# A change to a kernel

A Trainium2 kernel in Tile. Each change is traced through the code before it is run; then its result is given, and at the end why.

## The inputs

From the reference program:

~~~python
D_MODEL = 1024
BATCH = 1
SEQ = 1024
DEPTH = 1
DEC_BATCH = 8
DEC_SEQ = 4
PAST_LEN = 4096
PAGE_SIZE = 128
N_META = 16
HEAD_DIM = 64
N_ATTN_HEADS = 8
N_KV_HEADS = 2
GQA_REP = N_ATTN_HEADS // N_KV_HEADS
ATTN_WIDTH = N_ATTN_HEADS * HEAD_DIM
KV_WIDTH = N_KV_HEADS * HEAD_DIM
WINDOW = 128
BLOCK = 128
ROPE_THETA = 500000.0
ROPE_DIM = HEAD_DIM // 4
N_SSM_HEADS = 8
SSM_HEAD_DIM = 64
SSM_WIDTH = N_SSM_HEADS * SSM_HEAD_DIM
SSM_GROUPS = 2
D_STATE = 128
CONV_W = 4
CONV_DIM = SSM_WIDTH + 2 * SSM_GROUPS * D_STATE
CHUNK = 128
MIX_WIDTH = ATTN_WIDTH + SSM_WIDTH
D_IN_PROJ = ATTN_WIDTH + 2 * KV_WIDTH + SSM_WIDTH + CONV_DIM + N_SSM_HEADS
D_FF = 4 * D_MODEL
EPS = 1e-6
kernel_name = 'hymba_swa_sink_ssd_decoder_step'
_drawn_inputs = setup_inputs
def setup_inputs(seed: int = 0) -> dict:
    key = jax.random.key(seed)
    ks = jax.random.split(key, 24)
    f32 = jnp.float32
    nrm = lambda k, shape, s=1.0: (jax.random.normal(k, shape, f32) * s).astype(f32)
    cache_w = min(WINDOW, PAST_LEN)
    dt0 = jnp.exp(jax.random.uniform(ks[12], (DEPTH, N_SSM_HEADS), f32) * (np.log(0.1) - np.log(0.001)) + np.log(0.001))
    return {
        'x_prompt': nrm(ks[0], (BATCH, SEQ, D_MODEL)),
        'x_sample': nrm(ks[1], (DEC_BATCH, DEC_SEQ, D_MODEL)),
        'cache_k': nrm(ks[2], (DEPTH, DEC_BATCH, cache_w, N_KV_HEADS, HEAD_DIM)),
        'cache_v': nrm(ks[3], (DEPTH, DEC_BATCH, cache_w, N_KV_HEADS, HEAD_DIM)),
        'state_conv': nrm(ks[4], (DEPTH, DEC_BATCH, CONV_W - 1, CONV_DIM)),
        'state_ssm': nrm(ks[5], (DEPTH, DEC_BATCH, N_SSM_HEADS, SSM_HEAD_DIM, D_STATE), 0.5),
        'meta_tokens': nrm(ks[6], (N_META, D_MODEL)),
        'norm1_g': 1.0 + nrm(ks[7], (DEPTH, D_MODEL), 0.02),
        'w_in': nrm(ks[8], (DEPTH, D_MODEL, D_IN_PROJ), D_MODEL ** -0.5),
        'attn_sinks': nrm(ks[9], (DEPTH, N_ATTN_HEADS), 0.5),
        'attn_out_g': 1.0 + nrm(ks[10], (DEPTH, ATTN_WIDTH), 0.02),
        'conv_w': nrm(ks[11], (DEPTH, CONV_W, CONV_DIM), CONV_W ** -0.5),
        'conv_b': nrm(ks[13], (DEPTH, CONV_DIM), 0.02),
        'dt_bias': dt0 + jnp.log(-jnp.expm1(-dt0)),
        'a_log': jnp.log(jax.random.uniform(ks[14], (DEPTH, N_SSM_HEADS), f32, 1.0, 16.0)),
        'd_skip': 1.0 + nrm(ks[15], (DEPTH, N_SSM_HEADS), 0.1),
        'ssm_out_g': 1.0 + nrm(ks[16], (DEPTH, SSM_WIDTH), 0.02),
        'w_out': nrm(ks[17], (DEPTH, MIX_WIDTH, D_MODEL), MIX_WIDTH ** -0.5),
        'norm2_g': 1.0 + nrm(ks[18], (DEPTH, D_MODEL), 0.02),
        'w_up': nrm(ks[19], (DEPTH, D_MODEL, D_FF), D_MODEL ** -0.5),
        'w_down': nrm(ks[20], (DEPTH, D_FF, D_MODEL), D_FF ** -0.5),
        'norm_f_g': 1.0 + nrm(ks[21], (D_MODEL,), 0.02),
    }
def setup_inputs(seed=0):
    import zlib
    import numpy as np
    out = dict(_drawn_inputs(seed))
    spreads = {}
    factors = {'attn_sinks': 8.0,
     'attn_out_g': 5.097,
     'd_skip': 3.242,
     'ssm_out_g': 5.224,
     'norm2_g': 3.814,
     'norm_f_g': 2.755}
    for name, (base, spread) in spreads.items():
        noise = np.random.default_rng([zlib.crc32(name.encode()), seed]).standard_normal(out[name].shape)
        drawn = base * np.exp(spread * noise) if base else spread * noise
        out[name] = __import__('jax').numpy.asarray(drawn.astype(out[name].dtype))
    for name, factor in factors.items():
        out[name] = (out[name] * factor).astype(out[name].dtype)
    return out
~~~

## The kernel

This version passes the check below. Parts that the changes do not touch are left out, as marked.

~~~python
from contextlib import ExitStack
import numpy as np
import concourse.bass as bass
import concourse.tile as tile
from concourse import mybir
from concourse._compat import with_exitstack
F32 = mybir.dt.float32
F32R = mybir.dt.float32r
AF = mybir.ActivationFunctionType
ALU = mybir.AluOpType
PSUM = bass.MemoryType.PSUM
D = 1024
DFF = 4096
NSAMP, NMETA, SEQ = 32, 16, 1024
T = NSAMP + NMETA + SEQ
T0 = NSAMP + NMETA
NT = 9
# ... lines 18 to 21 left out
TOK = [(0, T0)] + [(T0 + 128 * (i - 1), 128) for i in range(1, NT)]
# ... lines 23 to 25 left out
TOKM = [(0, NSAMP)] + [(NSAMP + 128 * (i - 1), 128) for i in range(1, NT)]
# ... lines 27 to 34 left out
def _consts():
# ... lines 36 to 40 left out
    def put(name, a):
        a = np.asarray(a, np.float32)
        full = np.zeros((128, a.shape[1]), np.float32)
        full[:a.shape[0]] = a
        cols[name] = (at[0], at[0] + a.shape[1])
        at[0] += a.shape[1]
        parts.append(full)
    put("ident", np.eye(128))
    put("tri", (p <= f))
    blk = np.zeros((48, 48))
    for b in range(8):
        blk[4 * b:4 * b + 4, 4 * b:4 * b + 4] = 1
# ... lines 53 to 77 stand in the diff
    inv = (500000.0 ** (-np.arange(8) / 8.0)).astype(np.float32)
    ang = (pos[None, :] * inv[:, None]).astype(np.float32).astype(np.float64)
    cos, sin = np.ones((128, T)), np.zeros((128, T))
    for g in range(2):
        for half in range(2):
            rows = slice(64 * g + 8 * half, 64 * g + 8 * half + 8)
            cos[rows], sin[rows] = np.cos(ang), np.sin(ang) * (1 if half else -1)
    put("cos", cos)
    put("sin", sin)
    attn = at[0]
    prev, cur = np.where(f > p, 0.0, NEG), np.where(f <= p, 0.0, NEG)
    put("mask", np.concatenate([prev, cur, prev], axis=1))
# ... lines 90 to 92 left out
    put("mask1", np.concatenate([m1, cur], axis=1))
# ... lines 94 to 99 left out
    put("maskS", ms.transpose(1, 0, 2).reshape(128, 320))
    cols["resident"], cols["rope_"], cols["attn_"] = (0, resident), (attn - 2 * T, attn), (attn, at[0])
    return np.concatenate(parts, axis=1), cols
CONSTS, CCOL = _consts()
_V = [("g1", 8), ("g2", 8), ("ga", 4), ("gs", 4), ("cw", 32), ("cb", 8), ("gf", 8), ("dsk", 4), ("sink", 1), ("hv", 24)]
VCOL = {n: sum(w for _, w in _V[:i]) for i, (n, _) in enumerate(_V)}
NV = sum(w for _, w in _V)
def _pack(x_prompt, x_sample, cache_k, cache_v, state_conv, state_ssm, meta_tokens, norm1_g, w_in, attn_sinks,
          attn_out_g, conv_w, conv_b, dt_bias, a_log, d_skip, ssm_out_g, w_out, norm2_g, w_up, w_down, norm_f_g):
    blocks = lambda a: a.reshape(-1, 128, a.shape[1]).transpose(1, 0, 2)
    cols = lambda v: v.reshape(-1, 128).T
    x = np.concatenate([x_sample.reshape(NSAMP, D), meta_tokens, x_prompt[0]])
    xm = np.concatenate([x_sample.reshape(NSAMP, D), x_prompt[0]])
    gd = lambda v: v.reshape(2, 4, 64).transpose(0, 2, 1).reshape(128, 4)
    two = lambda v: np.repeat(v.reshape(4, 2).T, 64, axis=0)
    vec = [cols(norm1_g[0]), cols(norm2_g[0]), gd(attn_out_g[0]), cols(ssm_out_g[0]), cols(conv_w[0].reshape(-1)),
           cols(conv_b[0]), cols(norm_f_g), two(d_skip[0]), np.tile(np.repeat(attn_sinks[0], 4), 4)[:, None]]
    vec += [np.broadcast_to(v[0], (128, 8)) for v in (dt_bias, a_log, attn_sinks)]
    wo = w_out[0]
    wo_a = wo[:512].reshape(2, 4, 64, D).transpose(0, 2, 1, 3).reshape(128, 4, 8, 128)
    wo_s = wo[512:].reshape(4, 128, 8, 128).transpose(1, 0, 2, 3)
    st = state_ssm[0].reshape(8, 4, 128, 128)
    r = dict(
        xT=np.concatenate([blocks(x[a:a + w].T).reshape(128, -1) for a, w in CH], axis=1),
        xm=np.concatenate([blocks(xm[a:a + w].T).reshape(128, -1) for a, w in CM], axis=1),
# ... lines 125 to 128 left out
        wd=w_down[0].reshape(DFF // 128, 128, 2, 4, 128),
        ck=cache_k[0].transpose(2, 3, 0, 1).reshape(128, 8, 128),
        cv=cache_v[0].transpose(1, 0, 2, 3).reshape(128, 8, 128),
        sc=state_conv[0].reshape(24, 8, 128).transpose(2, 1, 0),
# ... lines 133 to 135 left out
        consts=CONSTS)
# ... lines 137 to 141 left out
def _unpack(o):
    y = np.concatenate([o['y'][:, 8 * a:8 * (a + w)].reshape(128, 8, w).transpose(2, 1, 0).reshape(w, D) for a, w in LASTQ])
    conv = o['cv_'].transpose(2, 1, 0).reshape(27, D)
    ks = np.concatenate([o['ko'], o['kn'].reshape(128, 8, 4)], axis=2)
    vs = np.concatenate([o['vo'].transpose(1, 0, 2), o['vn'].reshape(8, 4, 128)], axis=1)
    r = (y[NSAMP:].reshape(1, SEQ, D), y[:NSAMP].reshape(8, 4, D), o['kp'].T.reshape(1, 1, 128, 2, 64),
         o['vp'].reshape(1, 1, 128, 2, 64), conv[24:].reshape(1, 1, 3, D), o['hp'].T.reshape(1, 1, 8, 64, 128),
         ks.reshape(2, 64, 8, 128).transpose(2, 3, 0, 1)[None], vs.reshape(1, 8, 128, 2, 64),
         conv[:24].reshape(1, 8, 3, D), o['hsm'].transpose(2, 0, 1, 3).reshape(1, 8, 8, 64, 128))
    return tuple(np.ascontiguousarray(a) for a in r)
def f(ap):
    return ap.bitcast(F32)
@with_exitstack
def body(ctx: ExitStack, tc: tile.TileContext, xT, xm, win, wdt, wo, wu, wd, ck, cv, sc, st, sT, vec, consts,
         y, kp, vp, cv_, hp, ko, kn, vo, vn, hsm):
    nc = tc.nc
    PE, ACT, DVE, POOL, SP = nc.tensor, nc.scalar, nc.vector, nc.gpsimd, nc.sync
    vec_in, sc_in, st_in, sT_in = vec, sc, st, sT
    def pool(name, bufs=1, **kw):
        return tc.tile_pool(name=name, bufs=bufs, reuse_waits="tile", **kw)
    def mm(out, a, b, start, stop, on=False):
        PE.matmul(out, lhsT=a, rhs=b, start=start, stop=stop, skip_group_check=on)
    persist = ctx.enter_context(pool("persist"))
    wring = ctx.enter_context(pool("wring"))
    dram = ctx.enter_context(pool("dram", space=bass.MemoryType.DRAM))
# ... lines 167 to 171 left out
    def load_w(src, queue=SP, parts=1, eng=POOL, room=None):
# ... lines 173 to 192 left out
        SP.dma_start(out=raw, in_=wo[m, half])
        tag = "wlo" if m % 2 else "whi"
        hl = wring.tile([128, 2, 4, 128], F32R, name=tag, tag=tag, bufs=2)
        ACT.copy(out=hl[:, 0], in_=raw)
        eng.tensor_tensor(out=hl[:, 1], in0=raw, in1=f(hl[:, 0]), op=ALU.subtract)
        return hl[:, 0], hl[:, 1]
    class Ahead:
        def __init__(self, fns, n=1):
            self.fns, self.got, self.n = list(fns), [], n
        def more(self):
            if self.fns:
                self.got.append(self.fns.pop(0)())
        def next(self):
            while self.fns and len(self.got) <= self.n:
                self.more()
            return self.got.pop(0)
    def gemm(ps, w, act, k0=0):
        halves = isinstance(w[0], list)
        nk = 8 if halves else w[0].shape[1]
        for k in range(nk):
            for n, (a, b) in enumerate(((0, 0), (0, 1), (1, 0))):
                mm(ps, w[a][k // 4][:, k % 4, :] if halves else w[a][:, k, :], act[b][(k0 + k) // 4][:, (k0 + k) % 4, :], k == 0 and n == 0, k == nk - 1 and n == 2)
    def interleave(gemms, chains):
        gemms, chains, slot, live = iter(gemms), sorted(chains, key=lambda x: x[0]), 0, []
        more = True
        while more or live or chains:
            while chains and (chains[0][0] <= slot or not (more or live)):
                live.append(chains.pop(0)[1])
            live = [g for g in live if next(g, 1) is None]
            if more:
                more = next(gemms, 1) is None
            slot += 1
    nres = CCOL["resident"][1]
    cs = persist.tile([128, nres], F32, name="cs")
    where = {}
    def c(name, rows=128):
        a, b = CCOL[name]
        for t, (t0, t1) in where.values():
            if t0 <= a < t1:
                return t[:rows, a - t0:b - t0]
    def const_part(p, name, key):
        a, b = CCOL[key]
        t = cs if p is None else p.tile([128, b - a], F32, name=name)
        where[name] = (t, (a, b))
        return t, consts[:, a:b]
    const_part(None, "cs", "resident")
    ident = c("ident")
# ... lines 240 to 242 left out
    for _ in range(14):
        mm(idle[:, 0:128], ones, ones, True, True)
# ... lines 245 to 252 left out
    ACT.activation(out=warm, in_=nhalf[:, 0:1], func=AF.Exp)
    def rstd_of(out, ssq, n):
        w = out.shape[-1]
        DVE.tensor_scalar(out=out, in0=ssq, scalar1=1.0 / n, scalar2=EPS, op0=ALU.mult, op1=ALU.add)
        POOL.tensor_tensor(out=out, in0=out, in1=nhalf[:out.shape[0], :w], op=ALU.pow)
# ... lines 258 to 260 left out
    def act_tiles(chunks):
        return [[[p.tile([128, 4, w], F32R, name=f"act{q}{n}", tag=f"act{q}{n}") for p in (acta, actm)] for q in "hl"]
                for n, (_, w) in enumerate(chunks)]
# ... lines 264 to 271 left out
    dtr = kvp.tile([128, NT, 8], F32, name="dtr")
    kT = kvp.tile([128, T], F32, name="kT")
    vt = kvp.tile([128, NT, 128], F32, name="vt")
    xp = xb_s.enter_context(pool("xp"))
    xs = xp.tile([128, 4, CL], F32, name="xs")
    rtile = xp.tile([128, 4 * CL], F32, name="ropes", tag="bc")
    ropes = rtile[:, 0:2 * T]
    zd = dram.tile([128, 4, T], F32, name="zd")
# ... lines 280 to 286 stand in the diff
    HALF = [slice(0, 64), slice(64, 128)]
    def ps_tile(tag):
        return pps.tile([128, 512], F32, name=tag, tag=tag, bufs=1 if tag == "o" else 2)
    def rms_bcast(wk, eng, bank, sq, rows, n, *tags, late=0):
        eng.tensor_tensor(out=sq[:, 0:2], in0=sq[:, 0:2], in1=sq[:, 2:4], op=ALU.add)
        eng.tensor_tensor(out=sq[:, 0], in0=sq[:, 0], in1=sq[:, 1], op=ALU.add)
        yield
        yield
        ps = bank(*tags[:1])
        mm(ps[:rows, 256:257], sq[:, 0], ones[:, 0:1], True, True)
        rs = wk.tile([128, 1], F32, name="rsb", tag="rsb", bufs=2)
        rstd_of(rs[:rows], ps[:rows, 256:257], n)
        dg = wk.tile([128, 128], F32, name="dg", tag="dg", bufs=2)
        ACT.activation(out=dg[:rows, :rows], in_=ident[:rows, :rows], func=AF.Copy, scale=rs[:rows])
# ... lines 301 to 303 left out
        mm(ps[:, :rows], ones[:rows, :], dg[:rows, :rows], True, True)
        return ps
    rb1 = pa.tile([128, T], F32, name="rb1")
    rs1 = pa.tile([128, NT], F32, name="rs1")
# ... lines 308 to 312 left out
    def fetch(ch, q):
        c0, cw = CH[ch]
        tag, bufs, w = XSLOT[q]
        xts[ch, q] = pa.tile([128, w], F32, name=tag, tag=tag, bufs=bufs)[:, 0:2 * cw].rearrange("p (k t) -> p k t", k=2)
        SP.dma_start(out=xts[ch, q], in_=xT[:, 8 * c0 + 2 * q * cw:8 * c0 + 2 * (q + 1) * cw].rearrange("p (k t) -> p k t", k=2))
    def split_x(ch, q):
        xt = xts[ch, q]
        hi, lo = X[ch]
        for n in range(2):
# ... lines 322 to 324 left out
            ACT.activation(out=hk, in_=xt[:, n], func=AF.Copy, scale=g)
            DVE.scalar_tensor_tensor(out=lk, in0=xt[:, n], scalar=g, in1=f(hk), op0=ALU.mult, op1=ALU.subtract)
    def square_x(ch, q):
        cw, xt = CH[ch][1], xts.pop((ch, q))
# ... lines 329 to 331 left out
        if q % 2:
            DVE.tensor_tensor(out=s2[q - 1], in0=s2[q - 1], in1=s2[q], op=ALU.add)
        if q == 3:
            DVE.tensor_tensor(out=s2[0], in0=s2[0], in1=s2[2], op=ALU.add)
            DVE.tensor_tensor(out=s2[0][:, 0:cw], in0=s2[0][:, 0:cw], in1=s2[0][:, cw:], op=ALU.add)
    def norm_x(ch):
        c0, cw = CH[ch]
        acc = sums[SUMS[ch][0]]
        pt = ps_tile("o")
        for n, i in enumerate(CHT[ch]):
            a = TOK[i][0] - c0
            mm(pt[:, n:n + 1], acc[:, a:a + 128], ones[:, 0:1], True, True)
        dg = pa.tile([128, 384], F32, name="dg3", tag="thz", bufs=2).rearrange("p (n t) -> p n t", n=3)
        rs = rs1[:, 3 * ch:3 * ch + 3]
        rstd_of(rs, pt[:, 0:3], D)
        DVE.tensor_tensor(out=dg, in0=ident.unsqueeze(1).broadcast_to([128, 3, 128]), in1=rs.unsqueeze(2).broadcast_to([128, 3, 128]),
                          op=ALU.mult)
        yield
        ps = ps_tile("o")
        for n, i in enumerate(CHT[ch]):
            a, rows = TOK[i][0] - c0, TOK[i][1]
            mm(ps[:, a:a + rows], ones[:rows, :], dg[:rows, n, :rows], True, True)
        ACT.copy(out=rb1[:, c0:c0 + cw], in_=ps[:, :cw])
        tab = ropes.rearrange("p (n t) -> p n t", n=2)[:, :, c0:c0 + cw]
        DVE.tensor_tensor(out=tab, in0=tab, in1=ps[:, :cw].unsqueeze(1).broadcast_to([128, 2, cw]), op=ALU.mult)
    def scaled(out, ps, c0, cw):
        DVE.tensor_tensor(out=out, in0=ps, in1=rb1[:, c0:c0 + cw], op=ALU.mult)
    SWAP = [(i + 8) % 16 if i < 16 else i for i in range(32)]
    def rotate(dst, ps, c0, cw):
        rot = pa.tile([128, 384], F32, name="rot", tag="thz", bufs=2)[:, :cw]
        cos, sin = (c(n)[:, c0:c0 + cw] for n in ("cos", "sin"))
        DVE.stream_shuffle(out=rot, in_=ps, mask=SWAP)
        DVE.tensor_tensor(out=dst, in0=ps, in1=cos, op=ALU.mult)
        POOL.tensor_tensor(out=rot, in0=rot, in1=sin, op=ALU.mult)
        DVE.tensor_tensor(out=dst, in0=dst, in1=rot, op=ALU.add)
# ... lines 367 to 371 left out
        ACT.copy(out=dth[:, :, 0], in_=dtw)
        ACT.copy(out=dt0[:, :, 0], in_=dtw)
        DVE.tensor_tensor(out=dth[:, :, 1], in0=dtw, in1=f(dth[:, :, 0]), op=ALU.subtract)
    def dt_raw():
# ... lines 376 to 388 left out
        tp = ps_tile("o")
# ... lines 390 to 395 left out
        DVE.tensor_tensor(out=dtr, in0=dtr, in1=rs1.unsqueeze(2).broadcast_to([128, NT, 8]), op=ALU.mult)
        DVE.tensor_tensor(out=dtr, in0=dtr, in1=hv[:, 0:1, :].broadcast_to([128, NT, 8]), op=ALU.add)
# ... lines 398 to 402 left out
        SP.dma_start(out=two(ropes), in_=two(consts[:, a:b]))
    rooms = [[pa.tile([128, 8, 128], F32R, name=t, tag=t, bufs=1) for t in ("Qs", "kS")],
             [[pa.tile([128, 4, 128], F32R, name="pT", tag="pT", bufs=4) for n in range(2)] for _ in "hl"]]
    w0 = [load_w(win[0], ACT, 2, eng=DVE)]
    fetch(0, 0)
    SP.dma_start(out=vec, in_=vec_in)
# ... lines 409 to 419 left out
        POOL.tensor_copy(out=tail[:, m, 0:24].rearrange("p (b t) -> p b t", t=3), in_=seq[:, :, 4:7])
        POOL.tensor_copy(out=tail[:, m, 24:27], in_=cb[:, CONVL - 3:CONVL])
# ... lines 422 to 429 left out
        DVE.scalar_tensor_tensor(out=acc, in0=th, scalar=1.0, in1=acc, op0=ALU.add, op1=ALU.mult)
# ... lines 431 to 445 left out
    def values(ch, vs):
        tp = ps_tile("pt")
# ... lines 448 to 509 left out
        for n, tag, src in (("kcT", "Qs", ck), ("vc", "kS", cv)):
# ... lines 511 to 519 left out
        SP.dma_start(out=kp, in_=kT[:, T - 128:T])
        SP.dma_start(out=vp, in_=vt[:, 8, :])
        SP.dma_start(out=kn, in_=kT[:, 0:NSAMP])
        SP.dma_start(out=vn, in_=vt[:NSAMP, 0, :])
        bc.append(xp.tile([128, 4, CL], F32, name="bc", tag="bc"))
# ... lines 525 to 563 left out
        DVE.tensor_tensor_reduce(out=s_out[:, 0:W], in0=ps, in1=mask, scale=-scale, scalar=nsink, op0=ALU.add, op1=ALU.min,
                                 accum_out=nm)
# ... lines 566 to 568 left out
    def split_k(i):
        k0, w = TOK[i]
        for g in range(2):
            own, src = HALF[g], kT[HALF[g], k0:k0 + w]
# ... lines 573 to 577 left out
    def attn_block(i):
        q0, rows = TOK[i]
# ... lines 580 to 588 left out
        for g in range(2):
            own, oth = HALF[g], HALF[1 - g]
            src = qT[own, :, q0:q0 + rows]
# ... lines 592 to 620 left out
        for g in range(2):
            at = 0
            for n, (vi, kw) in enumerate(kb):
                tp = pps.tile([128, 512], F32, name="pt", tag="pt", bufs=2)
# ... lines 625 to 635 left out
        ACT.copy(out=qT[:, :, q0:q0 + rows], in_=o)
        yield from norm_o(i, o)
    START = [0] + [24 + round(3.3 * (i - 1)) for i in range(1, NT)]
    def late_of(i):
        if i == 0 or i == NT - 1:
            return 0
        taken = {START[n] + q for n in range(1, NT) for q in (3, 4)}
        return next(n for n in range(9) if START[i] + 8 + n not in taken)
    def norm_o(i, o_ps=None):
        r0, rows = TOK[i][0], TOKM[i][1]
        o = qT[:, :, r0:r0 + rows]
        sq = pa.tile([128, 4, 128], F32, name="sqo", tag="sqo", bufs=1)
        ACT.activation(out=sq[:, :, :rows], in_=o if o_ps is None else o_ps[:, :, :rows], func=AF.Square)
        ps = yield from rms_bcast(pa, POOL, ps_tile, sq[:, :, :rows], rows, 512, "o", "pt", late=late_of(i))
        DVE.tensor_tensor(out=o, in0=o, in1=ps[:, :rows].unsqueeze(1).broadcast_to([128, 4, rows]), op=ALU.mult)
    def attn_sample():
        kcT, vc = caches
        Q = pa.tile([128, 8, 2, 4, 4], F32, name="Qbd")
        POOL.memset(Q, 0.0)
        for g in range(2):
            gs = HALF[g]
            DVE.tensor_copy(out=Q[gs, :, g, :, :], in_=qT[gs, :, 0:32].rearrange("p r (b t) -> p b r t", t=4))
        yield
        SP.dma_start(out=ko, in_=kcT[:, :, 4:128])
        SP.dma_start(out=vo, in_=vc[4:128])
        po = pps.tile([128, 512], F32, name="o", tag="o", bufs=1)
        for s in range(2):
            ps = pps.tile([128, 512], F32, name="s", tag="s", bufs=2)
            for b4 in range(4):
                b = 4 * s + b4
                mm(ps[32 * b4:32 * b4 + 32, 0:128], Q[:, b].rearrange("p g r t -> p (g r t)"), kcT[:, b, :], True, True)
            mm(ps[:, 128:160], Q[:, 4 * s:4 * s + 4].rearrange("p b g r t -> p (b g r t)"), kT[:, 0:32], True, True)
            p = pa.tile([128, 161], F32, name="pS", tag="pS", bufs=1)
            nm = pa.tile([128, 1], F32, name="nmS", tag="nmS", bufs=2)
            sm = pa.tile([128, 1], F32, name="smS", tag="smS", bufs=2)
# ... lines 671 to 675 left out
            tp = pps.tile([128, 512], F32, name="pt", tag="pt", bufs=2)
            PE.transpose(tp[:, 0:128], p[:, 0:128], ident)
            PE.transpose(tp[:32, 128:256], p[:, 128:160], ident)
            pT = pa.tile([128, 512], F32, name="pT", tag="pT", bufs=4)
            ACT.copy(out=pT[:, 0:128], in_=tp[:, 0:128])
            ACT.copy(out=pT[:32, 128:256], in_=tp[:32, 128:256])
            yield
            mm(po[:, 128 * s:128 * s + 128], vt[:32, 0, :], pT[:32, 128:256], True, False)
            for b4 in range(4):
                a = 128 * s + 32 * b4
                mm(po[:, a:a + 32], vc[:, 4 * s + b4, :], pT[:, 32 * b4:32 * b4 + 32], False, b4 == 3)
        for g in range(2):
            gs = HALF[g]
            DVE.tensor_copy(out=qT[gs, :, 0:32].rearrange("p r (b t) -> p r b t", t=4),
                            in_=po[gs, 0:256].rearrange("p (b g r t) -> p g r b t", b=8, g=2, r=4)[:, g])
    def steps():
        F9 = NT * 8
        dtx = dtr.rearrange("p i h -> p (i h)")
        sc = pa.tile([128, 384], F32, name="sc", tag="thz", bufs=2)
        sc = [sc[:, n * F9:(n + 1) * F9] for n in range(4)]
        DVE.scalar_tensor_tensor(out=sc[0], in0=dtx, scalar=-1.0, in1=dtx, op0=ALU.mult, op1=ALU.max)
        ACT.activation(out=sc[0], in_=sc[0], func=AF.Exp, scale=-1.0)
        DVE.tensor_scalar(out=sc[1], in0=sc[0], scalar1=2.0, scalar2=None, op0=ALU.add)
        DVE.reciprocal(out=sc[1], in_=sc[1])
        DVE.tensor_tensor(out=sc[1], in0=sc[0], in1=sc[1], op=ALU.mult)
        DVE.tensor_tensor(out=sc[2], in0=sc[1], in1=sc[1], op=ALU.mult)
        DVE.tensor_scalar(out=sc[3], in0=sc[2], scalar1=1.0 / 17, scalar2=None, op0=ALU.mult)
        for n in range(15, 1, -2):
            DVE.scalar_tensor_tensor(out=sc[3], in0=sc[3], scalar=1.0 / n, in1=sc[2], op0=ALU.add, op1=ALU.mult)
        DVE.scalar_tensor_tensor(out=sc[3], in0=sc[3], scalar=1.0, in1=sc[1], op0=ALU.add, op1=ALU.mult)
        DVE.tensor_scalar(out=sc[0], in0=dtx, scalar1=0.0, scalar2=None, op0=ALU.max)
        DVE.scalar_tensor_tensor(out=dt.rearrange("p i h -> p (i h)"), in0=sc[3], scalar=2.0, in1=sc[0], op0=ALU.mult, op1=ALU.add)
        yield
        av = pa.tile([128, 8], F32, name="av")
        ACT.activation(out=av, in_=hv[:, 1, :], func=AF.Exp)
        dA = pa.tile([128, NT, 8], F32, name="dA")
        DVE.scalar_tensor_tensor(out=dA, in0=dt, scalar=-1.0, in1=av.unsqueeze(1).broadcast_to([128, NT, 8]), op0=ALU.mult, op1=ALU.mult)
        yield
        yield
        pc = pps.tile([128, 512], F32, name="s", tag="s", bufs=2)
        acum = pc[:, 0:F9].rearrange("p (i h) -> p i h", h=8)
        tot = pc[:, 128:128 + F9].rearrange("p (i h) -> p i h", h=8)
        mm(acum[:, 1:NT, :], c("tri"), dA[:, 1:NT, :], True, True)
        mm(tot[:, 1:NT, :], ones, dA[:, 1:NT, :], True, True)
# ... lines 720 to 736 stand in the diff
        split_k(0)
        yield
        yield from norm_o(0)
    def step_chain():
        yield from dt_raw()
        yield
        yield from steps()
    DVE.tensor_scalar(out=vec[:, V_CW:V_CB + 8], in0=vec[:, V_CW:V_CB + 8], scalar1=0.5, scalar2=None, op0=ALU.mult)
    DVE.tensor_scalar(out=sinkS, in0=sinkS, scalar1=-1.0, scalar2=None, op0=ALU.mult)
    DVE.tensor_scalar(out=hv[:, 2, :], in0=hv[:, 2, :], scalar1=-1.0, scalar2=None, op0=ALU.mult)
# ... lines 747 to 753 left out
    SP.dma_start(out=cs, in_=consts[:, :nres])
# ... lines 755 to 761 left out
    interleave(projections(), [(13, step_chain()), (16, first())] +
               [(START[i], attn_block(i)) for i in range(1, NT)])
    SP.dma_start(out=cv_, in_=tail)
# ... lines 765 to 767 left out
    kv_s.close()
    weights = Ahead([lambda m=m, half=half: load_wout(m, half, DVE if (m > 2 if half else m in (2, 3)) else POOL) for half in range(2) for m in range(8)], 2)
    weights.more()
    hd = dram.tile([128, 8, TM], F32, name="hd")
    he = dram.tile([128, 8, TM], F32, name="he")
    def ptile(tag="s"):
        return ppt.tile([128, 512], F32, name=tag, tag=tag, bufs=3 if tag == "s" else 1)
    att_s.close()
    sq = {}
# ... lines 777 to 813 stand in the diff
        POOL.tensor_copy(out=a[:, :, 0:32].rearrange("p j (b t) -> p j b t", t=4),
                         in_=b[:, :, 0:56].rearrange("p j (b t) -> p j b t", t=7)[:, :, :, 0:4])
        POOL.tensor_copy(out=a[:, :, 32:48], in_=b[:, :, 56:72])
    def load_kept(m, ch, wk):
        c0, cw = CM[ch]
        hb = wk.tile([128, 384], F32, name="hb", tag="hb", bufs=3)[:, :cw]
        SP.dma_start(out=hb, in_=hd[:, m, c0:c0 + cw])
        return hb
    def mixer_half(m, ch, w, hb, wk, eng, tag="s2"):
# ... lines 823 to 825 left out
        DVE.tensor_tensor(out=hb, in0=hb, in1=ps[:, :cw], op=ALU.add)
        if m == 0:
            ACT.activation(out=sq[ch], in_=hb, func=AF.Square)
        else:
            s2 = wk.tile([128, 384], F32, name="s2", tag=tag, bufs=1 if tag == "s2" else 4)
            ACT.activation(out=s2[:, :cw], in_=hb, func=AF.Square)
            eng.tensor_tensor(out=sq[ch], in0=sq[ch], in1=s2[:, :cw], op=ALU.add)
    def gained(m, out, x):
        ACT.activation(out=out, in_=x, func=AF.Copy, scale=vec[:, V_G2 + m:V_G2 + m + 1])
    xn = {}
    def wout_stream():
        ws = {}
        for m, ch in [(0, 0), (0, 1), (1, 0), (1, 1), (0, 2), (1, 2)] + [(m, ch) for m in range(2, 8) for ch in range(3)]:
            c0, cw = CM[ch]
            if m not in ws:
                ws[m] = weights.next()
            hb = sp.tile([128, 384], F32, name="hb", tag="hb", bufs=3)[:, :cw]
            SP.dma_start(out=hb, in_=xm[:, 8 * c0 + m * cw:8 * c0 + (m + 1) * cw])
            ps = gps()
            gemm(ps[:, :cw], ws[m], X[ch])
            DVE.tensor_tensor(out=hb, in0=hb, in1=ps[:, :cw], op=ALU.add)
            SP.dma_start(out=hd[:, m, c0:c0 + cw], in_=hb)
            yield
        acta_s.close()
        opb = act_s.enter_context(pool("opb", side="right"))
        ha = xn["ha"] = opb.tile([128, 8, TM], F32, name="ha")
        c2 = CM[2][0]
        first = [load_kept(0, ch, sp) for ch in range(2)]
        SP.dma_start(out=ha[:, 1], in_=hd[:, 1])
        SP.dma_start(out=ha[:, 2], in_=hd[:, 2])
        SP.dma_start(out=ha[:, 0, c2:], in_=hd[:, 0, c2:])
        for m in range(3, 8):
            SP.dma_start(out=ha[:, m], in_=hd[:, m])
        sq01 = opb.tile([128, CM[2][0]], F32, name="sq01")
        sq.update({ch: sq01[:, CM[ch][0]:CM[ch + 1][0]] for ch in range(2)})
        pieces = [(m, ch) for m in range(8) for ch in range(2)]
        weights.n = 3
        for m, ch in pieces:
            c0, cw = CM[ch]
            if ch == 0:
                w = weights.next()
            hb = ha[:, m, c0:c0 + cw] if m else first[ch]
            mixer_half(m, ch, w, hb, sp, DVE if m > 2 else POOL)
            if m == 0:
                SP.dma_start(out=he[:, m, c0:c0 + cw], in_=hb)
                gained(m, ha[:, m, c0:c0 + cw], hb)
            elif ch == 0 and m > 1:
                SP.dma_start(out=he[:, m - 1, 0:c2], in_=ha[:, m - 1, 0:c2])
            elif ch == 1 and m > 3:
                gained(m - 3, ha[:, m - 3, 0:c2], ha[:, m - 3, 0:c2])
            yield
        SP.dma_start(out=he[:, 7, 0:c2], in_=ha[:, 7, 0:c2])
        for m in (5, 6, 7):
            gained(m, ha[:, m, 0:c2], ha[:, m, 0:c2])
    def xcols(i):
        if i == 0:
            return xs0, bc0[:, 0:2], bc0[:, 2:4]
        a = conv_col(TOK[i][0])
        return xs[:, :, a:a + 128], bc[:, 0:2, a:a + 128], bc[:, 2:4, a:a + 128]
    hs = {}
    first_tile = []
# ... lines 887 to 893 stand in the diff
        for j in range(4):
            PE.transpose(px[:M, 128 * j:128 * j + 128], X_[:, j, :], ident)
        for g in range(2):
            PE.transpose(pb[:M, 128 * g:128 * g + 128], B_[:, g, :], ident)
        for g in range(2):
            mm(pb[:M, 256 + M * g:256 + M * g + M], B_[:, g, :], C_[:, g, :], True, True)
        for j in range(4):
            ACT.activation(out=X_[:, j, :], in_=X_[:, j, :], func=AF.Copy, scale=dsk[:, j:j + 1])
        xd = sp.tile([128, 8, 64], F32, name="xd", tag="xd", bufs=2)
        xw = sp.tile([128, 8, 64], F32, name="xw", tag="xw" + z, bufs=nb)
        Bt = sp.tile([128, 2, 128], F32, name="Bt", tag="Bt" + z, bufs=nb)
        Gm = sp.tile([128, 2, 128], F32, name="Gm", tag="Gm", bufs=2)
        DVE.tensor_tensor(out=xd[:M], in0=px[:M].rearrange("p (h d) -> p h d", h=8),
                          in1=dt[:M, i, :].unsqueeze(2).broadcast_to([M, 8, 64]), op=ALU.mult)
        POOL.tensor_tensor(out=xw[:M], in0=xd[:M], in1=te[:M, i, :].unsqueeze(2).broadcast_to([M, 8, 64]), op=ALU.mult)
        ACT.copy(out=Bt[:M], in_=pb[:M, 0:256].rearrange("p (g n) -> p g n", g=2))
        tri = c("tri") if i else c("tri0", 48)
        DVE.tensor_tensor(out=Gm[:M, :, :M], in0=pb[:M, 256:256 + 2 * M].rearrange("p (g n) -> p g n", g=2),
# ... lines 912 to 929 stand in the diff
        for j in range(4):
            for hh in range(2):
                h = 2 * j + hh
                mm(py[64 * hh:64 * hh + 64, j, :M], xd[:M, h, :], Mt[:M, h // 4, h % 4, :M], True, True)
        ps = ptile()
        hn = sp.tile([128, 512], F32, name="hn", tag="hn", bufs=2)
        k0 = 32 if i == 0 else 0
        if i:
            POOL.tensor_tensor(out=hn.rearrange("p (h d) -> p h d", h=8), in0=hs[i - 1].rearrange("p (h d) -> p h d", h=8),
                               in1=ex[:, i, :].unsqueeze(2).broadcast_to([128, 8, 64]), op=ALU.mult)
        for g in range(2):
            mm(ps[:, 256 * g:256 * g + 256], Bt[k0:M, g, :], xw[k0:M, 4 * g:4 * g + 4, :], True, True)
        if i:
            DVE.tensor_tensor(out=hn, in0=hn, in1=ps, op=ALU.add)
# ... lines 944 to 946 left out
        if i:
            pf = ptile("f").rearrange("p (j t) -> p j t", j=4)
            for j in range(4):
                mm(pf[:, j, :], hs[i - 1][:, 128 * j:128 * j + 128], C_[:, j // 2, :], True, True)
            DVE.tensor_tensor(out=eA, in0=pf, in1=eA, op=ALU.mult)
        DVE.tensor_tensor(out=X_, in0=X_, in1=py[:, :, :M], op=ALU.add)
        if i:
            DVE.tensor_tensor(out=X_, in0=X_, in1=eA, op=ALU.add)
        else:
            xS = sp.tile([96, 8, 64], F32R, name="xS")
            BS = sp.tile([96, 2, 128], F32R, name="BS")
            for S, src, q in ((xS, xw, 1), (BS, Bt, 2)):
                ACT.copy(out=S[0:32], in_=src[:32])
                ACT.copy(out=S[32 * (3 - q):32 * (4 - q)], in_=src[:32])
                DVE.tensor_tensor(out=S[32 * q:32 * q + 32], in0=src[:32], in1=f(S[0:32]), op=ALU.subtract)
            xw, Bt = xS, BS
            for j in range(4):
# ... lines 964 to 966 left out
                yield from sample_state(j, xw, Bt, eA)
        yield from gate(i)
    Bm = [None]
    states = {}
    def load_state(j):
        st = sp.tile([128, 8, 128], F32, name="st", tag="st", bufs=2)
        SP.dma_start(out=st, in_=st_in[j])
        sT = sp.tile([128, 8, 128], F32, name="sT", tag="sT", bufs=1)
        SP.dma_start(out=sT, in_=sT_in[j])
        states[j] = st, sT
    def sample_state(j, xw, Bt, eA):
        g = j // 2
        C_ = bc0[:, 2:4]
        if j % 2 == 0:
            Bm[0] = sp.tile([96, 8, 128], F32R, name="Bm", tag="Bm", bufs=1)
            POOL.tensor_tensor(out=Bm[0], in0=f(Bt[:, g, :]).unsqueeze(1).broadcast_to([96, 8, 128]),
                               in1=c("seqm", 96).unsqueeze(2).broadcast_to([96, 8, 128]), op=ALU.mult)
        if j == 0:
            load_state(0)
        st, sT = states.pop(j)
        yield
        pf = ptile()
        for s in range(2):
            for b4 in range(4):
                mm(pf[32 * b4:32 * b4 + 32, 128 * s:128 * s + 128], C_[:, g, 0:32], sT[:, 4 * s + b4, :], True, True)
        yo = sp.tile([128, 512], F32, name="yo", tag="xw0", bufs=1)[:, 0:256]
        ACT.copy(out=yo, in_=pf[:, 0:256])
# ... lines 994 to 996 left out
        tp = ptile()
        for s in range(2):
            PE.transpose(tp[:, 128 * s:128 * s + 128], yo[:, 128 * s:128 * s + 128], ident)
        t1 = sp.tile([128, 32], F32, name="t1s", tag="t1s", bufs=1)
        for s in range(2):
            own = tp[:, 144 * s:144 * s + 144].rearrange("p (b t) -> p b t", t=36)[:, :, 0:4]
            four = lambda a: a[:, 16 * s:16 * s + 16].rearrange("p (b t) -> p b t", t=4)
            DVE.tensor_tensor(out=four(t1), in0=own, in1=four(eA[:, j]), op=ALU.mult)
        DVE.tensor_tensor(out=xs0[:, j, 0:32], in0=xs0[:, j, 0:32], in1=t1, op=ALU.add)
        e8 = sp.tile([128, 512], F32, name="e8", tag="xw0", bufs=1)[:, 0:8]
        DVE.tensor_copy(out=e8, in_=eA[:, j, 3:32:4])
        for b in range(8):
            ACT.activation(out=st[:, b, :], in_=st[:, b, :], func=AF.Copy, scale=e8[:, b:b + 1])
        for half in range(2):
            tp = ptile()
            mm(tp, xw[:, 2 * j:2 * j + 2, :], Bm[0][:, 4 * half:4 * half + 4, :], True, True)
            DVE.tensor_tensor(out=st[:, 4 * half:4 * half + 4, :], in0=st[:, 4 * half:4 * half + 4, :],
                              in1=tp.rearrange("p (b w) -> p b w", b=4), op=ALU.add)
        SP.dma_start(out=hsm[j], in_=st)
    def gate(i):
        r0, rows = TOK[i][0], TOKM[i][1]
        y = xcols(i)[0][:, :, :rows]
        zt = sp.tile([128, 4, 128], F32, name="zt", tag="zt", bufs=2)
        SP.dma_start(out=zt[:, :, :rows], in_=zd[:, :, r0:r0 + rows])
        DVE.scalar_tensor_tensor(out=y, in0=y, scalar=0.5, in1=zt[:, :, :rows], op0=ALU.mult, op1=ALU.mult)
        sq = sp.tile([128, 4, 128], F32, name="sqy", tag="sqy", bufs=1)
        ACT.activation(out=sq[:, :, :rows], in_=y, func=AF.Square)
        yield
        ps = yield from rms_bcast(sp, DVE, ptile, sq[:, :, :rows], rows, 512)
        for j in range(4):
            DVE.scalar_tensor_tensor(out=y[:, j], in0=y[:, j], scalar=vec[:, V_GS + j:V_GS + j + 1], in1=ps[:, :rows],
                                     op0=ALU.mult, op1=ALU.mult)
# ... lines 1029 to 1043 stand in the diff
    up_s, ux_s = (ctx.enter_context(ExitStack()) for _ in range(2))
    xa = up_s.enter_context(pool("xa"))
    pu = up_s.enter_context(pool("pu"))
    pp5 = ctx.enter_context(pool("pp5", space=PSUM))
    nw = act_s.enter_context(pool("nw", side="right"))
    sq[2] = nw.tile([128, CM[2][1]], F32, name="sq2")
    rb = pu.tile([128, TM], F32, name="rb")
    OP = {}
    def operand(p, name):
# ... lines 1053 to 1056 left out
    def split_op(name, src):
        hi, lo = OP[name]
        for n in (slice(0, 2), slice(2, 4)):
            ACT.copy(out=hi[:, n], in_=src[:, n])
            DVE.tensor_tensor(out=lo[:, n], in0=src[:, n], in1=f(hi[:, n]), op=ALU.subtract)
    def token_norm(acc, w, wk, tag, slow=False):
# ... lines 1063 to 1065 left out
        for q, a in enumerate(at):
            mm(pt[:, q:q + 1], acc[:, a:a + 128], ones[:, 0:1], True, True)
        rs = wk.tile([128, 3], F32, name="rs3", tag="rs3", bufs=2)
        dg = wk.tile([128, 3, 128], F32, name="dg3", tag="dg3", bufs=1)
# ... lines 1070 to 1072 left out
        DVE.tensor_tensor(out=dg[:, :n], in0=ident.unsqueeze(1).broadcast_to([128, n, 128]),
                          in1=rs[:, :n].unsqueeze(2).broadcast_to([128, n, 128]), op=ALU.mult)
        yield
        ps = bank(tag)
        for q, a in enumerate(at):
            mm(ps[:, a:a + 128], ones, dg[:, q, :], True, True)
        return ps
    def row_norm(ch):
        c0, cw = CM[ch]
        ps = yield from token_norm(sq[ch], cw, nw, "c", True)
        ACT.copy(out=rb[:, c0:c0 + cw], in_=ps[:, :cw])
    norms2 = [row_norm(ch) for ch in range(3)]
    NPRE = 6
    u7 = [dram.tile([128, 7, TH], F32, name=f"u7_{p}") for p in range(16)]
    s1d = [dram.tile([128, 2, TQ], F32, name=f"s1d_{p}") for p in range(NPRE)]
# ... lines 1088 to 1092 left out
    def split_w(p, extra, src):
        w = ring7(p, extra)
        ACT.copy(out=w[:, 0], in_=src)
        DVE.tensor_tensor(out=w[:, 1], in0=src, in1=f(w[:, 0]), op=ALU.subtract)
        return w
    three = ((0, 0), (0, 1), (1, 0))
    two = lambda a: slice(TQ * a, TQ * a + TQ)
# ... lines 1100 to 1112 left out
    def prep_up(p, j, first):
# ... lines 1114 to 1132 left out
        src = {5: lambda: S_[p], 1: lambda: a11, 2: lambda: a12, 6: lambda: S_[p], 7: lambda: S3, 4: lambda: a22, 3: lambda: a12}[j]()
# ... lines 1134 to 1141 left out
    def copies(tag, ps, bufs=1):
# ... lines 1143 to 1150 left out
        DVE.scalar_tensor_tensor(out=x, in0=x, scalar=0.0, in1=rb[:, TH * half:TH * half + TH], op0=ALU.max, op1=ALU.mult)
# ... lines 1152 to 1243 left out
        ACT.copy(out=t[:, 0], in_=a)
        DVE.tensor_tensor(out=t[:, 1], in0=a, in1=f(t[:, 0]), op=ALU.subtract)
# ... lines 1246 to 1273 left out
        POOL.dma_start(out=he[:, m, c2:], in_=bs[:, m, c2:])
# ... lines 1275 to 1355 left out
        SP.dma_start(out=r, in_=wd[k + 16 * kh, :, mh])
# ... lines 1357 to 1368 left out
        SP.dma_start(out=x, in_=u7[k][:, SLOT[j]])
# ... lines 1370 to 1392 left out
        ACT.copy(out=t[:, 0], in_=x)
        DVE.tensor_tensor(out=t[:, 1], in0=x, in1=f(t[:, 0]), op=ALU.subtract)
# ... lines 1395 to 1405 left out
        DVE.tensor_tensor(out=q2[:, 0:2], in0=q2[:, 0:2], in1=q2[:, 2:4], op=ALU.add)
# ... lines 1407 to 1426 left out
    def diag(rs, q):
        dg = hpool.tile([128, 128], F32, name="dg1", tag=f"dg{q}", bufs=2)
        DVE.tensor_scalar(out=dg, in0=ident, scalar1=rs[:, q:q + 1], scalar2=None, op0=ALU.mult)
# ... lines 1430 to 1432 left out
        for a, dg in zip(starts(c), dgs):
# ... lines 1434 to 1467 left out
        ACT.copy(out=w2[k][:, 0], in_=x)
        DVE.tensor_tensor(out=w2[k][:, 1], in0=x, in1=f(w2[k][:, 0]), op=ALU.subtract)
    def split_acts(t, x):
        ACT.copy(out=t[:, 0], in_=x)
        DVE.tensor_tensor(out=t[:, 1], in0=x, in1=f(t[:, 0]), op=ALU.subtract)
# ... lines 1473 to 1520 left out
        DVE.tensor_scalar(out=part[:, 0:nt], in0=pt[:, 0:nt], scalar1=1.0 / D, scalar2=EPS, op0=ALU.mult, op1=ALU.add)
# ... lines 1522 to 1527 left out
        DVE.scalar_tensor_tensor(out=rs, in0=pt[:, 0:nt], scalar=1.0 / D, in1=part[:, 0:nt], op0=ALU.mult, op1=ALU.add)
        POOL.tensor_tensor(out=rs, in0=rs, in1=nhalf[:, 0:nt], op=ALU.pow)
# ... lines 1530 to 1533 left out
        ACT.copy(out=kept[:, :w], in_=fac2[:, :w])
# ... lines 1535 to 1544 left out
        SP.dma_start(out=x, in_=wd[k + 16, :, 0])
# ... lines 1546 to 1548 left out
        SP.dma_start(out=x, in_=u7[k][:, SLOT[2], part_(c)])
# ... lines 1550 to 1601 left out
~~~

## The check

Each version is built for the chip and then run in the instruction-level simulator with its race detector on. The run must end, and the outputs must be finite and agree with the reference within bounds. A version can fail by a data race, a semaphore race, a deadlock, NaN or inf, wrong values, a read of memory that it has not written, or a refusal by the build. The simulator fills memory that was never written with NaN and refuses most reads of bytes that still belong to an earlier tile. Tile gives a tile its slot at its first write; tiles of one tag take their slots in the order in which the code first writes them, while other ready work may be reordered; a deadlock over slots is found when the kernel is built. The race detector takes semaphore waits and drains, with what follows from them, as order. Queue order serves between TensorE's matmuls and transposes, except in the row-tile case below; on another engine it does not order a compute instruction's write after an earlier compute instruction's read, whatever the distance. It also counts as data races, when nothing orders them, two engines on one PSUM bank and 32-partition quadrant, reads included; two matmuls from different row tiles of one tiling mode into one bank and quadrant; and two Pool instructions in which different Q7 cores both read or both write the same 16 partitions, the cores being counted from each operand's start partition. A wait on an engine's compute instruction covers its earlier compute instructions. Most reads of SBUF or PSUM bytes last written under another tensor's name are refused, padding included.

## Change 1, to the kernel above

~~~diff
--- before.py
+++ after.py
@@ -53,25 +53,8 @@
     blk[32:, 32:] = 1
     put("tri0", blk * (np.arange(48)[:, None] <= np.arange(48)[None, :]))
     put("blk0", blk)
-    delta = np.zeros((128, 8))
-    mm = np.zeros((128, 2))
-    sel = np.zeros((128, 4, 128))
-    for r in range(128):
-        k = r % 32
-        delta[r, k % 8] = 1
-        if k < 16:
-            for j in range(4):
-                for hh in range(2):
-                    if k % 8 == 2 * j + hh:
-                        sel[r, j, hh * 64:hh * 64 + 64] = 1
-            mm[r] = (0, 1)
-        else:
-            mm[r] = (1, 0)
-    put("delta", delta)
-    put("mm", mm)
     put("seqm", np.tile(np.kron(np.eye(8), np.ones((4, 1))), (3, 1)))
     resident = at[0]
-    put("sel", sel.reshape(128, 512))
     pos = np.zeros(T, np.float32)
     for t in range(T):
         pos[t] = 4096 + t % 4 if t < NSAMP else t - NSAMP
@@ -280,7 +263,9 @@
     dt = xp.tile([128, NT, 8], F32, name="dt")
     te = xp.tile([128, NT, 8], F32, name="te")
     ex = xp.tile([128, NT, 8], F32, name="ex")
-    A4 = xp.tile([128, NT, 32], F32, name="A4")
+    nA = xp.tile([128, NT, 8], F32, name="nA")
+    ad = dram.tile([NT * 8, 128], F32, name="ad")
+    ed = dram.tile([NT * 8, 128], F32, name="ed")
     X = act_tiles(CH)
     pa = w2.enter_context(pool("pa"))
     pps = w2.enter_context(pool("pps", space=PSUM))
@@ -720,17 +705,21 @@
         mm(acum[:48, 0, :], c("tri0", 48), dA[:48, 0, :], True, True)
         mm(tot[:48, 0, :], c("blk0", 48), dA[:48, 0, :], True, True)
         yield
-        Ah = pa.tile([128, NT, 8], F32R, name="Ah")
         Ac = pa.tile([128, NT, 8], F32, name="Ac")
+        POOL.memset(Ac[:, 0], 0.0)
         for rows, s in ((128, slice(1, NT)), (48, slice(0, 1))):
             DVE.tensor_copy(out=Ac[:rows, s], in_=acum[:rows, s])
-            ACT.copy(out=Ah[:rows, s], in_=acum[:rows, s])
             DVE.tensor_tensor(out=te[:rows, s], in0=tot[:rows, s], in1=Ac[:rows, s], op=ALU.subtract)
             ACT.activation(out=ex[:rows, s], in_=tot[:rows, s], func=AF.Exp)
             ACT.activation(out=te[:rows, s], in_=te[:rows, s], func=AF.Exp)
-            DVE.tensor_copy(out=A4[:rows, s, 0:8], in_=f(Ah[:rows, s]))
-            DVE.tensor_tensor(out=A4[:rows, s, 8:16], in0=Ac[:rows, s], in1=f(Ah[:rows, s]), op=ALU.subtract)
-            DVE.tensor_scalar(out=A4[:rows, s, 16:32], in0=A4[:rows, s, 0:16], scalar1=-1.0, scalar2=None, op0=ALU.mult)
+        DVE.tensor_scalar(out=nA, in0=Ac, scalar1=-1.0, scalar2=None, op0=ALU.mult)
+        yield
+        tp = ps_tile("o")
+        PE.transpose(tp[:F9, 0:128], Ac.rearrange("p i h -> p (i h)"), ident)
+        for n, (dst, func) in enumerate(((ad, AF.Copy), (ed, AF.Exp))):
+            t = pa.tile([F9, 128], F32, name=f"At{n}")
+            ACT.activation(out=t, in_=tp[:F9, 0:128], func=func)
+            SP.dma_start(out=dst, in_=t)
     def first():
         yield from attn_sample()
         kS.append(pa.tile([128, 2, 2, 2, 128], F32R, name="kS", tag="kS"))
@@ -777,37 +766,18 @@
     w3 = ExitStack()
     sp = w3.enter_context(pool("sp"))
     ppt = w3.enter_context(pool("ppt", space=PSUM))
-    selr = sp.tile([128, 4, 128], F32R, name="selr")
-    a, b = CCOL["sel"]
-    POOL.dma_start(out=selr.rearrange("p j q -> p (j q)"), in_=consts[:, a:b])
-    mmc = c("mm")
-    LR = {}
-    def exponents(rows, w, s):
-        n = w // 32
-        tp = ptile()
-        PE.transpose(tp[:w, :rows], A4[:rows, s, :], ident[:rows, :rows])
-        if n > 1:
-            L = sp.tile([128, 4, 128], F32R, name="L", tag="L", bufs=1)
-            Tr = sp.tile([128, 4, 128], F32R, name="Tr", tag="Tr", bufs=1)
-            R = sp.tile([128, 8, 128], F32R, name="R", tag="R", bufs=1)
-            POOL.memset(f(L), 0.0)
-            POOL.memset(f(Tr), 0.0)
-        else:
-            L = sp.tile([128, 1, T0], F32R, name="L0")
-            Tr = sp.tile([128, 1, T0], F32R, name="Tr0")
-            R = sp.tile([128, 8, 128], F32R, name="R0", tag="Bm", bufs=1)
-        tm = sp.tile([128, 128], F32, name="tm", tag="dg", bufs=2)
-        DVE.tensor_scalar(out=tm[:w, :rows], in0=tp[:w, :rows], scalar1=mmc[:w, 1:2], scalar2=mmc[:w, 0:1], op0=ALU.mult, op1=ALU.add)
-        for h in range(0, 8, 4):
-            DVE.tensor_tensor(out=R[:w, h:h + 4, :rows], in0=tm[:w, :rows].unsqueeze(1).broadcast_to([w, 4, rows]),
-                              in1=c("delta", w)[:, h:h + 4].unsqueeze(2).broadcast_to([w, 4, rows]), op=ALU.mult)
-        for q in range(n):
-            rr = slice(32 * q, 32 * q + 32)
-            DVE.tensor_scalar(out=L[rr, q, :rows], in0=tp[rr, :rows], scalar1=mmc[rr, 0:1], scalar2=mmc[rr, 1:2],
-                              op0=ALU.mult, op1=ALU.add)
-            ACT.copy(out=Tr[rr, q, :rows], in_=tp[rr, :rows])
-        for q, i in enumerate(range(s.start, s.stop)):
-            LR[i] = (L[:w, q], R[:w], Tr[:w, q], selr[:w])
+    DEC = {}
+    def decays(i):
+        M = TOK[i][1]
+        z = "0" if i == 0 else ""
+        Ab = sp.tile([128, 8, M], F32, name="Ab", tag="Ab" + z, bufs=1 if i == 0 else 2)
+        SP.dma_start(out=Ab[:M], in_=ad[8 * i:8 * i + 8, 0:M].unsqueeze(0).broadcast_to([M, 8, M]))
+        eA = sp.tile([128, 4, M], F32, name="eA", tag="eA" + z, bufs=1 if i == 0 else 2)
+        for hh in range(2):
+            src = ed[8 * i:8 * i + 8, 0:M].rearrange("(j q) t -> q j t", q=2)[hh]
+            SP.dma_start(out=eA[HALF[hh]], in_=src.unsqueeze(0).broadcast_to([64, 4, M]))
+        DEC[i] = Ab, eA
+        yield
     xs0 = sp.tile([128, 4, T0], F32, name="xs0")
     bc0 = sp.tile([128, 4, T0], F32, name="bc0")
     for a, b in ((xs0, xs), (bc0, bc)):
@@ -887,7 +857,7 @@
     def ssd(i):
         r0, M = TOK[i]
         X_, B_, C_ = xcols(i)
-        L, R, Tr, sl = LR[i]
+        Ab, eA = DEC.pop(i)
         z = "0" if i == 0 else ""
         nb = 1 if i == 0 else 2
         px, pb = ptile(), ptile()
@@ -912,18 +882,12 @@
                           in1=tri.unsqueeze(1).broadcast_to([M, 2, M]), op=ALU.mult)
         yield
         Mt = sp.tile([128, 2, 4, 128], F32, name="Mt", tag="Mt", bufs=2)
+        for h in range(8):
+            ACT.activation(out=Mt[:M, h // 4, h % 4, :M], in_=Ab[:M, h], func=AF.Exp, bias=nA[:M, i, h:h + 1])
         for g in range(2):
-            pd = ptile()
-            mm(pd[:M, :4 * M], L[:, :M], R[:, 4 * g:4 * g + 4, :M], True, True)
             mt = Mt[:M, g, :, :M]
-            ACT.activation(out=mt, in_=pd[:M, :4 * M].rearrange("p (r t) -> p r t", r=4), func=AF.Relu, scale=-1.0)
-            ACT.activation(out=mt, in_=mt, func=AF.Exp, scale=-1.0)
-            DVE.tensor_tensor(out=mt, in0=mt, in1=Gm[:M, g, :M].unsqueeze(1).broadcast_to([M, 4, M]), op=ALU.mult)
-        eA = sp.tile([128, 4, M], F32, name="eA", tag="eA" + z, bufs=nb)
-        pe = ptile()
-        for j in range(4):
-            mm(pe[:, j * M:j * M + M], sl[:, j, :], Tr[:, :M], True, True)
-        ACT.activation(out=eA, in_=pe[:, :4 * M].rearrange("p (j t) -> p j t", j=4), func=AF.Exp)
+            DVE.scalar_tensor_tensor(out=mt, in0=mt, scalar=1.0, in1=Gm[:M, g, :M].unsqueeze(1).broadcast_to([M, 4, M]),
+                                     op0=ALU.min, op1=ALU.mult)
         yield
         yield
         py = ptile("y").rearrange("p (j t) -> p j t", j=4)
@@ -1029,15 +993,10 @@
         hi, lo = act_cols(X, i)
         ACT.copy(out=hi, in_=y)
         POOL.tensor_tensor(out=lo, in0=y, in1=f(hi), op=ALU.subtract)
-    def decays(i):
-        exponents(*((48, 32, slice(0, 1)) if i == 0 else (128, 128, slice(i, i + 4))))
-        yield
-    def mixer(i):
-        if i == 0:
-            yield from decays(i)
-        yield from ssd(i)
-    interleave(wout_stream(), [(12 if i == 5 else round(2.25 * i), mixer(i)) for i in range(NT)] +
-               [(1, decays(1)), (10, decays(5))])
+    def at_slot(i):
+        return 12 if i == 5 else round(2.25 * i)
+    interleave(wout_stream(), [(max(0, at_slot(i) - 2), decays(i)) for i in range(NT)] +
+               [(at_slot(i), ssd(i)) for i in range(NT)])
     SP.dma_start(out=hp, in_=hs[8])
     w3.close()
     xb_s.close()
~~~

### Trace

1. The hunks, in order.
 - `_consts`: drops `delta`, `mm` and `sel`. The resident block shrinks by 10 columns, and `sel` leaves the span between resident and `cos`.
 - `xp` pool: `A4 [128,9,32]` goes, `nA [128,9,8]` comes, and there are DRAM tiles `ad` and `ed`, `[72,128]` each.
 - `steps()`: `Ah` and the `A4` writes go. Added are a Pool memset of `Ac[:,0]`, `nA`, a transpose into PSUM tag "o", tiles `At0`/`At1`, and two stores.
 - Mixer setup: `selr` and `exponents` (tags L, Tr, R, L0, Tr0, `R0` on "Bm", `tm` on "dg") go. `decays(i)` fills `Ab` and `eA`.
 - `ssd`: pops `DEC`. Eight Exp activations use `bias=nA`, then a min/mult replaces the matmul, Relu and Exp. The `pe` matmuls go.
 - Scheduling: nine `decays` chains and nine `ssd` chains.

2. Constants. Does a removed column shift another range? `put` records ranges from `at[0]`, and `rope_` is `(attn - 2 * T, attn)`, where `attn` is taken just after `sin`. The `resident` range still ends after `seqm`. The names `tri`, `tri0`, `blk0` and `seqm` remain resident. The `mm` removed here is a local of `_consts`, not the matmul helper. Closed.

3. The meaning of the old exponents. A row with k<16 has `mm=(0,1)`, so L is 1 and R is A_t·delta. A row with k≥16 has L = -A_s and R = delta. The sum is A_t - A_s with partition s and free index t. Relu(-pd) followed by Exp(-x) gave exp(min(A_t - A_s, 0)). The new form is `Exp` of `Ab[s,h,t]` + `nA[s,i,h]`, then min with 1. Since min(exp(x),1) = exp(min(x,0)), the formula is the same. Head order: `Mt[:M, h // 4, h % 4]` matches `R[:, 4*g:4*g+4]`.

4. Written bytes in `Ac`. The transpose reads all `[128,72]`. For i=0 the copy writes rows 0..47 only. `POOL.memset(Ac[:, 0], 0.0)` has put 0 in rows 48..127 of those 8 columns. For i=1..8 `Ac[:128, 1:9]` is written whole. The memset and the DVE copy overlap on rows 0..47, and Tile's tracking of write after write orders them. `nA` reads the full `Ac`, also defined.

5. Transpose shapes. Input is `[128,72]`, identity `[128,128]`, output `tp[:72, 0:128]`, which is 512 bytes in one bank. Row 8*i+h holds token t of tile i. Both activations read rows 0..71 and both are on ACT, so no second engine touches that bank while they run, apart from the ordered PE write. `At0` and `At1` differ in name, hence in tag. Each store is `[72,128]` to `[72,128]`. Source and destination are SBUF and DRAM, so no DMA touches PSUM.

6. Tag "o" has one slot. Can `tp` hang against `po` in `attn_sample`, which starts at slot 16 while the step chain starts at 13? Whichever is written first in the code gets the slot first. If `po` is first, its remaining matmuls need `vt`, `vc` and `pT`, none made from `tp`. If `tp` is first, its readers are two ACT copies that need only `At0` and `At1`. Neither waits on the other's result beyond the slot. Other ready PE work can be placed ahead of the blocked transpose. No cycle.

7. `Ab` load. For i=0: M=48, source rows 0..7, columns 0..47, broadcast to `[48,8,48]`, destination `Ab[:48]`. For i=4: rows 32..39, `[128,8,128]`. For i=8: rows 64..71, the last of 72. Every row was written by the `ad` store. A source may repeat in a DMA, and the destination names each element once. The outermost dims are 48 or 128, and the descriptors, even if counted at 512-byte runs, number at most about 1024, far below the limit of 65,535 per engine that the Trainium skill's DMA page gives. The read after the DRAM write crosses SDMA engines, where the skill demands the completion semaphore; `ad` and `ed` are Tile tiles, so the dependency is tracked.

8. `eA` load. `rearrange("(j q) t -> q j t", q=2)[hh]` selects rows 8i+2j+hh, giving `[4,M]`, broadcast over 64 partitions into `eA[HALF[hh]]`. The removed `sel` placed head 2j+hh on `hh * 64:hh * 64 + 64`, for k<16 (high plus low). Equal to the new layout. `ed` is Exp(A), equal to the old Exp of `pe`. For i=0 all 48 columns are filled, so `eA[:, j, 3:32:4]` is defined.

9. The chain order. `at_slot` is 0,2,4,7,9,12,14,16,18. The `decays` starts are 0,0,2,5,7,10,12,14,16. At slot 0 the stable sort puts `decays(0)` and `decays(1)` before `ssd(0)`, so `DEC.pop(0)` finds its entry. `ssd(1)` at 2 follows `decays(1)` at 0; `ssd(8)` at 18 follows 16. No missing key.

10. Slots of `Ab` and `eA`, two each. `decays(3)` at slot 5 needs tile 1's slot; `Ab(1)` is last read at slot 3, and `eA(1)` from slot 5 onward. The tightest case is `decays(7)` at 14, while `ssd(5)`, begun at 12, reads `eA` from about slot 15. The write of `eA(7)` then waits for a release traced later. Does `ssd(5)` need anything behind it? It needs `hs[4]`, its own `Ab`/`eA`, and its `zt` load on SP. None depends on `eA(7)`, and other ready SP work may be placed ahead. Tile 0 has its own tags "Ab0" and "eA0". No cycle.

11. Space, per partition. First phase: `xp` falls by 1152-288 = 864, and `pa` rises by 1024-288 = 736, so the total shrinks by 128 plus at least 40 from `cs`. Mixer phase: removed are `selr` 2048, L 2048, Tr 2048, R 4096, L0 192 and Tr0 192, together 10624. Added are `Ab` 8192 and `Ab0` 1536, together 9728. "Bm", "dg" and both `eA` tags were there already. The total falls by 896.

12. Range of the new Exp. Above the diagonal A_t - A_s is positive. With a up to 16 and dt near 0.15 for a head whose `dt_bias` stems from 0.1, 128 steps reach about 300, beyond fp32 exp's 88. So `Mt` may hold inf for a moment. Does it spread? The first operation is `op0=ALU.min` with 1.0, giving 1, before the product with `Gm`, whose masked entries are 0. inf·0 is never formed, so no NaN reaches the matmul. A check on every intermediate would object; the stated requirement names the outputs. This stays the open risk. Below the diagonal the values are at most 1.

13. Operand legality and reads. The fused DVE op has two SBUF inputs starting at partition 0, same quadrant. `bias=nA[:M, i, h:h + 1]` is `[M,1]` fp32. `Mt[:M,…,:M]` is fully written by eight activations before the two DVE ops. `py` reads the same region. The removed ACT and matmul work carried no explicit waits. `eA` updated in place by DVE follows its two loads by tracking.

14. Weighing. The formula, head order, written bytes, slots and space all close. The riskiest access is the broadcast read of `ad`/`ed`, closed by their being tracked DRAM tiles written whole by `SP.dma_start(out=dst, in_=t)`. The remaining doubt is the transient inf of step 12, which `op0=ALU.min` bounds before use. The forecast is that the version passes, with an objection to inf as the main alternative.

Verdict before the run: it passes the check (chance of passing: 70 in 100).

### Result

The version produced NaN or inf.

~~~text
NonfiniteError: dt.float32@Ab_3271_set+256:[[1024, 128], [1, 128]]_acted has 61 nonfinite elements, 0.372314453125%
~~~

## Trying a fix

Step 12's transient inf is the fault: the message's `Ab` operand, 128 by 128 at `+256` (head 2 of rows of 1024), yields 61 nonfinite Exp results, 61/16384 = 0.3723 %. The activation is refused before `op0=ALU.min` runs. The bound must precede Exp.

~~~diff
--- before.py
+++ after.py
@@ -883,10 +883,11 @@
         yield
         Mt = sp.tile([128, 2, 4, 128], F32, name="Mt", tag="Mt", bufs=2)
-        for h in range(8):
-            ACT.activation(out=Mt[:M, h // 4, h % 4, :M], in_=Ab[:M, h], func=AF.Exp, bias=nA[:M, i, h:h + 1])
         for g in range(2):
             mt = Mt[:M, g, :, :M]
-            DVE.scalar_tensor_tensor(out=mt, in0=mt, scalar=1.0, in1=Gm[:M, g, :M].unsqueeze(1).broadcast_to([M, 4, M]),
-                                     op0=ALU.min, op1=ALU.mult)
+            DVE.tensor_tensor(out=mt, in0=Ab[:M, 4 * g:4 * g + 4, :],
+                              in1=nA[:M, i, 4 * g:4 * g + 4].unsqueeze(2).broadcast_to([M, 4, M]), op=ALU.add)
+            DVE.tensor_scalar(out=mt, in0=mt, scalar1=0.0, scalar2=None, op0=ALU.min)
+            ACT.activation(out=mt, in_=mt, func=AF.Exp)
+            DVE.tensor_tensor(out=mt, in0=mt, in1=Gm[:M, g, :M].unsqueeze(1).broadcast_to([M, 4, M]), op=ALU.mult)
         yield
         yield
~~~

The Vector engine forms A_t - A_s and clamps it to at most 0, so every Exp result in `Mt` lies between 0 and 1. The value equals the old min(exp(x), 1). No tile or byte is added, and all operands start at partition 0. The first write of `Mt` moves to the Vector engine, which could alter the schedule, and later tiles may hide a fault the stop concealed. Both risks look small beside the closed arithmetic. Chance of passing: 85 in 100.

The patched version passed the check.

The run confirms that bounding A_t - A_s before `Exp` clears the nonfinite values, with build, races and outputs accepted (not run on a chip). The patch cures the overflow itself. It gives up adding -A_s through the activation's bias, which now takes separate Vector additions and clamps. The DRAM broadcasts and the new chains stay. No other printed line of the change shows an unbounded positive exponent.

## Why change 1 failed

The deciding rule is the checker's: an activation's own result must be finite, even where the next instruction would bound it. It comes from the message itself. Before the change, `func=AF.Relu, scale=-1.0` bounded the exponent and `func=AF.Exp, scale=-1.0` followed.

On a chip (not run) the harm is likely nil. The ScalarE page gives +Inf→+Inf for exp; min with 1 would then likely yield 1, and `Gm` is 0 there.

The trace in hindsight. Step 12 found the overflow and kept it as an open risk, but gave it too little weight because "the stated requirement names the outputs". That reading is incomplete, since the check also lists "NaN or inf" among the failures without limiting it to the outputs. Step 14 named an objection to the inf only as the alternative to a pass; it should have been the forecast, since the trace's own estimate of about 300 lies far beyond 88.

Step 3 proved min(exp(x),1) = exp(min(x,0)) and left the changed range of the intermediate unexamined until step 12. The removed lines, set beside the new ones, showed that the bound had moved to the other side of `Exp`; the patched version puts it back in front.

Step 12 also names the wrong side. With s on partitions and t on the free axis, `put("tri", (p <= f))` keeps t ≥ s, on and above the diagonal; the overflow lies below it.

The slot starts in step 9 and the byte sums in step 11 recount correctly, though the 896 counts the `sp` pool alone and leaves out what `xp` and `cs` also give up.

To carry over. When a change moves a clamp from before `Exp` to after it, bound the largest exponent over all elements, masked ones included: this checker refuses an inf in the activation's own output even if the next instruction removes it.
